# A change to a kernel

A Trainium2 kernel in raw Bass. Each change is traced through the code before it is run; then its result is given, and at the end why.

## The inputs

From the reference program:

~~~python
D_MODEL = 1024
BATCH = 1
SEQ = 512
DEPTH = 2
CHUNK = 64
N_META = 16
N_MIXERS = 2
ATTN_WINDOW = 128
WINDOW_CHUNKS = ATTN_WINDOW // CHUNK
HEAD_DIM = 64
N_Q_HEADS = D_MODEL // HEAD_DIM
N_KV_HEADS = N_Q_HEADS // 4
GQA_GROUP = N_Q_HEADS // N_KV_HEADS
Q_DIM = N_Q_HEADS * HEAD_DIM
KV_DIM = N_KV_HEADS * HEAD_DIM
QKV_DIM = Q_DIM + 2 * KV_DIM
GLA_HEADS = 4
GLA_KEY_DIM = D_MODEL // 2
GLA_VAL_DIM = D_MODEL
GLA_DK = GLA_KEY_DIM // GLA_HEADS
GLA_DV = GLA_VAL_DIM // GLA_HEADS
GLA_GATE_RANK = 16
GLA_TAU = 16.0
GLA_IN_DIM = 2 * GLA_KEY_DIM + 2 * GLA_VAL_DIM + GLA_GATE_RANK
N_GROUPS = 4
EXPERTS_PER_GROUP = 4
N_EXPERTS = N_GROUPS * EXPERTS_PER_GROUP
TOP_K = 2
D_EXPERT = D_MODEL // 4
DEEPNORM_ALPHA = (2 * DEPTH) ** 0.25
DEEPNORM_BETA = (8 * DEPTH) ** -0.25
LN_EPS = 1e-5
RMS_EPS = 1e-6
N_ATTN_LAYERS = (DEPTH + 1) // 2
N_GLA_LAYERS = DEPTH // 2
kernel_name = "hybrid_swa_sink_gla_hier_moe_deepnorm"
_drawn_inputs = setup_inputs
def setup_inputs(seed: int = 0) -> dict:
    key = jax.random.key(seed)
    ks = jax.random.split(key, 24)
    def w(k, shape, fan_in, gain=1.0):
        return jax.random.normal(k, shape, jnp.float32) * (fan_in ** -0.5) * gain
    na, ng = N_ATTN_LAYERS, N_GLA_LAYERS
    return {
        'x': jax.random.normal(ks[0], (BATCH, SEQ, D_MODEL), jnp.float32),
        'meta_tokens': jax.random.normal(ks[1], (N_META, D_MODEL), jnp.float32),
        'attn_w_in': w(ks[2], (na, D_MODEL, QKV_DIM), D_MODEL),
        'attn_sinks': 0.5 * jax.random.normal(ks[3], (na, N_Q_HEADS), jnp.float32),
        'attn_w_out': w(ks[4], (na, Q_DIM, D_MODEL), Q_DIM, DEEPNORM_BETA),
        'gla_w_in': w(ks[5], (ng, D_MODEL, GLA_IN_DIM), D_MODEL),
        'gla_w_gate_up': w(ks[6], (ng, GLA_GATE_RANK, GLA_KEY_DIM), GLA_GATE_RANK),
        'gla_b_gate': 0.1 * jax.random.normal(ks[7], (ng, GLA_KEY_DIM), jnp.float32),
        'gla_norm_g': 1.0 + 0.02 * jax.random.normal(ks[8], (ng, GLA_VAL_DIM), jnp.float32),
        'gla_w_out': w(ks[9], (ng, GLA_VAL_DIM, D_MODEL), GLA_VAL_DIM, DEEPNORM_BETA),
        'moe_w_group': w(ks[10], (DEPTH, D_MODEL, N_GROUPS), D_MODEL),
        'moe_b_group': 0.01 * jax.random.normal(ks[11], (DEPTH, N_GROUPS), jnp.float32),
        'moe_w_router': w(ks[12], (DEPTH, N_GROUPS, D_MODEL, EXPERTS_PER_GROUP), D_MODEL),
        'moe_b_router': 0.01 * jax.random.normal(ks[13], (DEPTH, N_GROUPS, EXPERTS_PER_GROUP), jnp.float32),
        'moe_w_gate': w(ks[14], (DEPTH, N_EXPERTS, D_MODEL, D_EXPERT), D_MODEL),
        'moe_w_up': w(ks[15], (DEPTH, N_EXPERTS, D_MODEL, D_EXPERT), D_MODEL),
        'moe_w_down': w(ks[16], (DEPTH, N_EXPERTS, D_EXPERT, D_MODEL), D_EXPERT, DEEPNORM_BETA),
        'ln_g': 1.0 + 0.02 * jax.random.normal(ks[17], (DEPTH, 2, D_MODEL), jnp.float32),
        'ln_b': 0.02 * jax.random.normal(ks[18], (DEPTH, 2, D_MODEL), jnp.float32),
    }
def setup_inputs(seed=0):
    import zlib
    import numpy as np
    out = dict(_drawn_inputs(seed))
    spreads = {}
    factors = {'attn_sinks': 6.341,
     'gla_b_gate': 4.829,
     'gla_norm_g': 8.0,
     'moe_b_group': 5.502,
     'moe_b_router': 8.0}
    for name, (base, spread) in spreads.items():
        noise = np.random.default_rng([zlib.crc32(name.encode()), seed]).standard_normal(out[name].shape)
        drawn = base * np.exp(spread * noise) if base else spread * noise
        out[name] = __import__('jax').numpy.asarray(drawn.astype(out[name].dtype))
    for name, factor in factors.items():
        out[name] = (out[name] * factor).astype(out[name].dtype)
    return out
~~~

## The kernel

This version passes the check below. Parts that the changes do not touch are left out, as marked.

~~~python
from contextlib import ExitStack
import concourse.bass as bass
from concourse import mybir
F32 = mybir.dt.float32
F32R = mybir.dt.float32r
BF16 = mybir.dt.bfloat16
I32 = mybir.dt.int32
U32 = mybir.dt.uint32
ALU = mybir.AluOpType
ACT = mybir.ActivationFunctionType
X = mybir.AxisListType.X
P = 128
D = 1024
KD = D // P
SEQ = 512
META = 16
L = SEQ + META
TILES = SEQ // P
MT = TILES
# ... lines 20 to 31 left out
NE = NG * EPG
FE = 256
KF = FE // P
# ... lines 35 to 43 left out
RING = 8
# ... lines 45 to 49 left out
U_MOE0 = 20
U_GL = U_MOE0 + 6 * NE
U_GV = U_GL + 9
U_GR = U_GV + 8
U_GO = U_GR + 8
U_MOE1 = U_GO + 8
U_END = U_MOE1 + 6 * NE
def build_trunk(nc, x, meta_tokens, attn_w_in, attn_sinks, attn_w_out, gla_w_in, gla_w_gate_up, gla_b_gate,
                gla_norm_g, gla_w_out, moe_w_group, moe_b_group, moe_w_router, moe_b_router, moe_w_gate,
                moe_w_up, moe_w_down, ln_g, ln_b, out):
    ctx = ExitStack()
    with ctx:
# ... lines 62 to 65 left out
        def scratch(name, shape):
            return nc.dram_tensor(name, shape, F32, kind="Internal").ap()
        h1_d = scratch("h1_d", (L, D))
        h2_d = scratch("h2_d", (L, D))
        h3_d = scratch("h3_d", (SEQ, D))
        r_d = scratch("r_d", (SEQ, D))
        y_d = [scratch(f"y{l}_d", (2 * L, D)) for l in range(2)]
        w_raw = sb("w_raw", [P, RING, UNIT], F32)
        w_hi = sb("w_hi", [P, RING, UNIT], F32R)
        w_lo = sb("w_lo", [P, RING, UNIT], F32R)
# ... lines 76 to 91 left out
        zrow = sb("zrow", [P, 2, D], F32)
        gb = sb("gb", [P, 2, D], F32)
# ... lines 94 to 115 left out
        xg = take(2 * D).rearrange("p (b n) -> p b n", b=2)
        sil = take(2 * FE).rearrange("p (b n) -> p b n", b=2)
        hid = take(2 * FE).rearrange("p (b n) -> p b n", b=2)
        rt = take(2048)
        hot_at = take(TILES * D + D)
        hot = hot_at.bitcast(BF16).rearrange("p (t e n) -> p t e n", t=TILES + 1, e=NE)
        ysb = hot_at[:, 0:2 * D].rearrange("p (b n) -> p b n", b=2)
        take(D)
        ov_gu = hot_at[:, 0:KD * 2 * FE].rearrange("p (k m c) -> p k m c", k=KD, m=2)
        ov_dn = hot_at[:, KD * 2 * FE:KD * 2 * FE + D]
        ov_dn2 = take(D)
# ... lines 127 to 131 left out
        ov_hT = take(KF * P).rearrange("p (f n) -> p f n", f=KF)
        ov_y = xg[:, 0, :]
        ov_xT = xg[:, 1, :].rearrange("p (k n) -> p k n", k=KD)
        ycomb = arena[:, ARENA - 4 * D:ARENA].rearrange("p (b k n) -> p b k n", b=2, k=2)
# ... lines 136 to 138 left out
        gv_at = take(TILES * D)
        gv = gv_at.rearrange("p (t n) -> p t n", t=TILES)
        la, lm, cb, eb, fb, scan0, gl_t = (gv_at[:, i * L:(i + 1) * L] for i in range(7))
        o_sb = take(D)
        vm = o_sb[0:META, :]
        state = take(GH * DV).rearrange("p (h n) -> p h n", h=GH)
        rbuf = take(D)
# ... lines 146 to 153 left out
        bank = ctx.enter_context(nc.psum_tensor("bank", [P, 8, 512], F32))
# ... lines 155 to 161 left out
        ps_h = bank[:, 1, 0:2 * P].rearrange("p (f n) -> p f n", f=KF)
        ps_rank = bank[:, 4, 0:(TILES + 2) * NE].rearrange("p (t e) -> p t e", e=NE)
        ps_tab = bank[:, 4, 256:256 + 3 * NE].rearrange("p (e c) -> p e c", c=3)
        raw_landed = [sem(f"raw_landed{s}") for s in range(RING)]
        hi_done = sem("hi_done")
        lo_done = sem("lo_done")
# ... lines 168 to 170 left out
        def unit_src(u):
# ... lines 172 to 181 left out
            if u < U_MOE0:
# ... lines 183 to 197 left out
        order = [MT] + list(range(TILES))
        steps = [(i, order[i], g) for i in range(len(order)) for g in range(NKV)]
        NS = len(steps)
        def rows(t):
            return META if t == MT else P
        def cols(t):
            return slice(t * P, t * P + rows(t))
        def blocks(t):
            return 1 if t == MT else 2
        def width(t):
            return META if t == MT else 2 * P
        tp_order = [("x", t) for t in order]
        for n in range(NS):
            tp_order.append(("p", n))
            if n % NKV == 1 and n >= 9:
# ... lines 213 to 226 stand in the diff
        tp_full = sem("tp_full")
        tp_hi = sem("tp_hi")
        tp_lo = sem("tp_lo")
        q_full = sem("q_full")
        q_out = sem("q_out")
        kv_full = sem("kv_full")
        v_out = sem("v_out")
        side_done = sem("side_done")
        s_full = sem("s_full")
        s_read = sem("s_read")
        front_done = sem("front_done")
        exp_done = sem("exp_done")
# ... lines 239 to 250 left out
        def per_layer(name):
            return [sem(f"{name}{l}") for l in range(2)]
        exp_asked = per_layer("exp_asked")
        exp_given = per_layer("exp_given")
        chosen = per_layer("chosen")
        rank_full = per_layer("rank_full")
        hot_ready = per_layer("hot_ready")
        tab_full = per_layer("tab_full")
        idx_ready = per_layer("idx_ready")
        gathered = [sem(f"gathered{b}") for b in range(2)]
        xt_full = sem("xt_full")
        x_hi_done = sem("x_hi_done")
        x_lo_done = sem("x_lo_done")
        gu_used = sem("gu_used")
        silu_done = sem("silu_done")
        mul_done = sem("mul_done")
        ht_full = sem("ht_full")
        h_hi_done = sem("h_hi_done")
        h_lo_done = sem("h_lo_done")
        dn_used = sem("dn_used")
# ... lines 271 to 277 stand in the diff
        ov_g = per_layer("ov_g")
        ov_s = per_layer("ov_s")
        ov_dve = per_layer("ov_dve")
        ov_pe = per_layer("ov_pe")
        ov_act = per_layer("ov_act")
        h2_tp = sem("h2_tp")
        h2_hi = sem("h2_hi")
        h2_lo = sem("h2_lo")
        gprm = sem("gprm")
        gb_ng = sem("gb_ng")
        glow_full = sem("glow_full")
        glow_out = sem("glow_out")
# ... lines 290 to 330 left out
        for t in range(TILES):
            if t >= 1:
                gtp_order.append(("o", t - 1))
            if t >= 2:
                gtp_order.append(("h", t - 2))
        gtp_order += [("o", TILES - 1), ("h", TILES - 2), ("h", TILES - 1)]
        gtp_at = {k: n for n, k in enumerate(gtp_order)}
        GM = TILES * GH
        def ub_wait(eng, m):
            if m // GH < TILES - 1:
                eng.wait_ge(ub_full, m + 1)
        def o_at(t):
# ... lines 343 to 348 stand in the diff
            for r in range(1, ROUNDS):
                with eng.If(n >= r):
                    if unroll:
                        for e in range(NE):
                            body(r, e)
                    else:
                        with eng.Fori(0, NE) as e:
                            body(r, e)
        def moe_tiles(l):
            return list(range(TILES)) + ([MT] if l == 0 else [])
        block = ctx.enter_context(nc.Block())
        @block.sync
        def _(sp):
            def load_unit(u):
                s = u % RING
                if u >= RING:
                    sp.wait_ge(lo_done, u - RING + 1)
                src, shape = unit_src(u)
                dst = w_raw[:, s, :]
                if shape:
                    n = shape[0] // 2
                    dst = dst.rearrange("p (k c) -> p k c", k=shape[0])[:, :, 0:src.shape[2]]
                    halves = [(dst[:, h * n:h * n + n, :], src[:, h * n:h * n + n, :]) for h in range(2)]
                else:
                    n = UNIT // 2
                    halves = [(dst[:, h * n:h * n + n], src[:, h * n:h * n + n]) for h in range(2)]
                for d, a in halves:
                    sp.dma_start(d, a).then_inc(raw_landed[s], 16)
            def load_gu(l, s, e, j, ready):
# ... lines 378 to 396 stand in the diff
            with nc.allow_non_contiguous_dma(reason="the low-rank gate's 16 columns"):
                for u in range(U_GL, U_MOE1):
                    load_unit(u)
            load_moe(1)
        @block.gpsimd
        def _(pool):
            def load_x(i):
                t = order[i]
                src = meta_tokens if t == MT else x[0][t * P:(t + 1) * P, :]
                return pool.dma_start(zrow[:rows(t), i % 2, :], src).then_inc(x_landed[i % 2], 16)
            load_x(0)
            load_x(1)
# ... lines 409 to 437 left out
            pool.dma_start(sink_b[:], attn_sinks.rearrange("a h -> (a h)").partition_broadcast(P)).then_inc(prm[0], 16)
# ... lines 439 to 441 left out
            for l in range(2):
# ... lines 443 to 448 left out
                pool.dma_start(b_rt[:, l, 0:NG], moe_b_group[l].partition_broadcast(P)).then_inc(prm[1], 16)
                pool.dma_start(b_rt[:, l, NG:], moe_b_router[l].rearrange("g e -> (g e)").partition_broadcast(P)
                               ).then_inc(prm[1], 16)
            pool.dma_start(gb[:, 0, :], ln_g[0, 0].partition_broadcast(P)).then_inc(prm[2], 16)
            pool.dma_start(gb[:, 1, :], ln_b[0, 0].partition_broadcast(P)).then_inc(prm[2], 16)
            pool.wait_ge(tp_full, len(order))
            for i in range(len(order)):
                if i >= 2:
                    pool.wait_ge(h_stored[i % 2], 16 * (i // 2))
                    pool.wait_ge(tp_full, tp_at[("h", i - 2)] + 1)
                t = order[i]
                src = meta_tokens if t == MT else x[0][t * P:(t + 1) * P, :]
                k = (len(order) + 1 - i % 2) // 2
# ... lines 462 to 469 stand in the diff
                        pool.wait_ge(xt_full, NE * l + b - 1)
                    pool.indirect_dma_start(xg[:, b % 2, :], None, src,
                                            bass.IndirectOffsetOnAxis(ap=idx[:, 0, b:b + 1].bitcast(U32), axis=0),
                                            bounds_check=src.shape[0] - 1, oob_is_err=False).then_inc(gathered[b % 2], 16)
                gather(0)
                gather(1)
                for b in range(NE):
                    if b + 2 < NE:
                        gather(b + 2)
                    pool.wait_ge(y_out, NE * l + b + 1)
                    pool.indirect_dma_start(y_d[l], bass.IndirectOffsetOnAxis(ap=idx[:, 1, b:b + 1].bitcast(U32),
                                                                              axis=0),
# ... lines 482 to 488 stand in the diff
                    pool.indirect_dma_start(ov_y, None, src,
                                            bass.IndirectOffsetOnAxis(ap=ov_idx[:, 0:1].bitcast(U32), axis=0),
                                            bounds_check=src.shape[0] - 1, oob_is_err=False).then_inc(ov_g[l], 16)
                    pool.wait_ge(ov_act[l], 4 * q + 4)
                    pool.indirect_dma_start(y_d[l], bass.IndirectOffsetOnAxis(ap=ov_idx[:, 1:2].bitcast(U32), axis=0),
                                            ov_y, None, bounds_check=2 * L - 1,
                                            oob_is_err=False).then_inc(ov_s[l], 16)
                    if e == NE - 1:
                        pool.wait_ge(ov_s[l], 16 * q + 16)
                further(pool, l, more, unroll=True)
                for n, t in enumerate(moe_tiles(l)):
# ... lines 500 to 503 left out
                    R = rows(t)
                    pool.dma_start(zrow[:R, n % 2, :], src[cols(t), :]).then_inc(comb_landed[n % 2][l], 16)
# ... lines 506 to 515 left out
            pool.dma_start(gb[:, 0, :], gla_norm_g[0].partition_broadcast(P)).then_inc(gb_ng, 16)
# ... lines 517 to 520 left out
            for c in range(2):
                src = (ln_g, ln_b)[c]
                pool.dma_start(gb[:, c, :], src[1, 0].partition_broadcast(P)).then_inc(gb_l3, 16)
# ... lines 524 to 544 left out
        def raw_unit(u):
            raw = w_raw[:, u % RING, :]
            return raw.rearrange("p (k f c) -> p f k c", k=KD, f=2) if u < U_K else raw
        def split_unit(w, u):
            s = u % RING
# ... lines 550 to 553 left out
        def unit_used(eng, u):
            if u < U_K:
                eng.wait_ge(q_full, 2 * (u // 2) + 2)
            elif u < U_V:
                eng.wait_ge(q_full, u + 1)
            elif u < U_AO:
                eng.wait_ge(kv_full, len(order))
            elif u < U_MOE0:
                eng.wait_ge(ao_used, u - U_AO + 1)
            elif u < U_GL:
                eng.wait_ge(dn_used, 2 * NE - (U_GL - 1 - u))
            elif u == U_GL:
                eng.wait_ge(glow_full, 1)
            elif u < U_GV:
                eng.wait_ge(qk_full, u - U_GL)
            elif u < U_GO:
                n = (u - U_GV) // 4
                eng.wait_ge(gv_full, (5, 10, 14, 18)[n])
            elif u < U_MOE1:
# ... lines 573 to 585 stand in the diff
            n = 1
            for d in shape:
                n *= d
            a = rt[:, rt_at[0]:rt_at[0] + n]
            rt_at[0] += n
            names = "abcd"[:len(shape)]
            if len(shape) > 1:
                a = a.rearrange(f"p ({' '.join(names)}) -> p {' '.join(names)}", **dict(zip(names, shape)))
            return a
        rt_lg = rt_take(RTW, NG + NE)
        rt_g = rt_take(RTW, 1)
        rt_a = rt_take(RTW, EPG)
# ... lines 598 to 624 left out
        def _(act):
# ... lines 626 to 632 left out
            def split_hi(u):
                s = u % RING
                act.wait_ge(raw_landed[s], 32 * (u // RING + 1))
                if u >= RING:
                    unit_used(act, u - RING)
                nc.scalar.activation(split_unit(w_hi, u), raw_unit(u), ACT.Copy).then_inc(hi_done, 1)
# ... lines 639 to 649 left out
            while u < RING:
# ... lines 651 to 667 left out
            def exps(n):
                i, t, g = steps[n]
                R, W = rows(t), width(t)
# ... lines 671 to 676 left out
            def copy_t(key, R, sub=None):
# ... lines 678 to 682 left out
                elif what == "h":
                    act.wait_ge(rt_full, k + 1)
                if sub:
                    src, dst = ps_t[0:META, 0::2, 0:R], tpose[0:META, 0::2, 0:R]
                else:
                    src, dst = ps_t[:, :, 0:R], tpose[:, :, 0:R]
                nc.scalar.activation(dst, src, ACT.Copy).then_inc(tp_hi, 1)
# ... lines 690 to 704 left out
                if n % NKV == 1 and n >= 9:
                    j = n // NKV - 2
                    store_h(act, j)
                    copy_t(("h", j), rows(order[j]))
            j = len(order) - 2
            rsqrt(ln_st[:, 13:14], ln_st[:, 14:15])
            store_h(act, j)
            for u in range(U_MOE0, U_MOE0 + RING):
                split_hi(u)
            copy_t(("h", j), P)
            rsqrt(ln_st[:, 13:14], ln_st[:, 14:15])
            store_h(act, j + 1)
# ... lines 717 to 726 stand in the diff
                NT = len(moe_tiles(l))
                for k in range(2):
                    act.wait_ge(exp_asked[l], k + 1)
# ... lines 730 to 753 stand in the diff
                    js = [j for j in range(6) if l == 0 or 8 + 6 * b + j < 6 * NE]
# ... lines 755 to 771 stand in the diff
                        rows_e = w[l].rearrange("e d f -> (e d) f")[bass.ds(e * D, D), :]
                        act.dma_start(ov_gu[:, :, m, :], rows_e.rearrange("(k p) c -> p k c", p=P)
                                      ).then_inc(ov_w[l], 16)
                    down = moe_w_down[l].rearrange("e f d -> (e f) d")
                    act.dma_start(ov_dn, down[bass.ds(e * FE, P), :]).then_inc(ov_w[l], 16)
                    act.dma_start(ov_dn2, down[bass.ds(e * FE + P, P), :]).then_inc(ov_w[l], 16)
                    act.wait_ge(ov_pe[l], 5 * q + 2)
                    nc.scalar.activation(ov_xT, ps_t[:, :, :], ACT.Copy).then_inc(ov_act[l], 1)
                    act.wait_ge(ov_pe[l], 5 * q + 3)
                    nc.scalar.activation(sil[:, 0, :], ps_gu[:, 0:FE], ACT.Silu).then_inc(ov_act[l], 1)
                    act.wait_ge(ov_pe[l], 5 * q + 4)
                    nc.scalar.activation(ov_hT, ps_h[:, :, :], ACT.Copy).then_inc(ov_act[l], 1)
# ... lines 784 to 797 left out
            moe_act(0, U_MOE0)
# ... lines 799 to 830 left out
            for c in range(4):
                for t in ([MT] if c < 2 else []) + list(range(TILES)):
                    n += 1
                    act.wait_ge(gv_full, n)
                    src = bank[:, 6 + n % 2, :]
                    if c < 2:
                        dst = vm[:, 512 * c:512 * c + 512] if t == MT else gv[:, t, 512 * c:512 * c + 512]
                        nc.scalar.activation(dst, src[:rows(t), :], ACT.Copy).then_inc(gv_out, 1)
                    else:
# ... lines 840 to 842 left out
                        nc.scalar.activation(r_piece(m), src, ACT.Silu).then_inc(gv_out, 1)
# ... lines 844 to 896 left out
            for u in range(U_MOE1, U_MOE1 + RING):
# ... lines 898 to 904 left out
            moe_act(1, U_MOE1)
# ... lines 906 to 908 left out
        def _(dve):
# ... lines 910 to 915 left out
            def split_lo(u):
                dve.wait_ge(hi_done, u + 1)
                nc.vector.tensor_tensor(split_unit(w_lo, u), raw_unit(u), split_unit(w_hi, u).bitcast(F32),
                                        ALU.subtract).then_inc(lo_done, 1)
# ... lines 920 to 937 left out
            while u < RING:
# ... lines 939 to 961 left out
            for i in range(len(order)):
                t = order[i]
                R = rows(t)
# ... lines 965 to 970 left out
                elif t + 1 < TILES:
# ... lines 972 to 1037 left out
            def norm(z, R, y, residual, ready):
# ... lines 1039 to 1050 left out
                mark(nc.vector.tensor_tensor(z, z, gb[:R, 0, :], ALU.mult))
                settle()
                ready(nc.vector.tensor_tensor(z, z, gb[:R, 1, :], ALU.add))
            def norm_attn(i):
                t = order[i]
                R = rows(t)
# ... lines 1057 to 1068 left out
            dve.wait_ge(prm[2], 32)
            for n in range(NS):
                back(n)
                if n >= 1:
                    o_split(n - 1)
                if n < 2:
                    split_lo(18 + n)
                if n + 2 < NS:
                    front(n + 2)
                if n % NKV == 3 and n >= 7:
                    norm_attn(n // NKV - 1)
            o_split(NS - 1)
# ... lines 1081 to 1090 stand in the diff
                shape = list(v.shape)
                mark(nc.vector.tensor_reduce(m, v, X, ALU.max))
                settle()
                mark(nc.vector.tensor_tensor(c, v, m.to_broadcast(shape), ALU.is_equal))
                settle()
                mark(nc.vector.tensor_tensor(c, c, rev4[:].unsqueeze(1).to_broadcast(shape), ALU.mult))
                settle()
                mark(nc.vector.tensor_reduce(rt_m[:, 0:shape[1], :], c, X, ALU.max))
                settle()
                mark(nc.vector.tensor_tensor(oh, c, rt_m[:, 0:shape[1], :].to_broadcast(shape), ALU.is_equal))
                settle()
            def moe_dve(l, u0, logits):
# ... lines 1103 to 1162 left out
                    for e in range(NE):
                        last = nc.vector.tensor_scalar(hot[:, n, e, :], slot_id[:], rt_rm[:, n, e:e + 1], None,
                                                       ALU.is_equal)
                    last.then_inc(hot_ready[l], 1)
                dve.wait_ge(tab_full[l], 1)
                tab = rt_q[:, 0:3, :].rearrange("p t (e c) -> p (t e c)", c=1).rearrange("p (e c) -> p e c", c=3)
                mark(nc.vector.tensor_copy(tab, ps_tab))
                settle()
                mark(nc.vector.tensor_tensor(tab[:, :, 1:2], tab[:, :, 0:1], tab[:, :, 1:2], ALU.add))
                settle()
                mark(nc.vector.tensor_scalar(idx[:, 0, :].unsqueeze(2), tab[:, :, 1:2], -1.0, None, ALU.add))
                nc.vector.scalar_tensor_tensor(out=idx[:, 1, :].unsqueeze(2), in0=tab[:, :, 1:2], scalar=-1.0,
# ... lines 1175 to 1188 stand in the diff
                        x_low(b + 1)
                    js = [j for j in range(6) if l == 0 or 8 + 6 * b + j < 6 * NE]
# ... lines 1191 to 1203 stand in the diff
                    def own(ins):
                        n_d[0] += 1
                        return ins.then_inc(ov_dve[l], 1)
                    def own_done():
                        dve.wait_ge(ov_dve[l], 9 * q + n_d[0])
                    own(nc.vector.tensor_copy(ov_rm[:, 0:NT].unsqueeze(2), rt_rm[:, w, bass.ds(e, 1)]))
                    own(nc.vector.tensor_copy(ov_ids[:, 0:NT, :].unsqueeze(2), ids[:, w, bass.ds(e, 1), :]))
                    own_done()
                    own(nc.vector.tensor_scalar(ov_rm[:, 0:NT], ov_rm[:, 0:NT], float(P * r), None, ALU.subtract))
                    own_done()
                    for n in range(NT):
                        last = nc.vector.tensor_scalar(ov_hot[:, n, :], slot_id[:], ov_rm[:, n:n + 1], None,
                                                       ALU.is_equal)
                    own(last)
                    dve.wait_ge(ov_pe[l], 5 * q + 1)
                    own(nc.vector.tensor_copy(ov_tab[:, 0:3], bank[:, 4, 256:259]))
                    own_done()
                    own(nc.vector.tensor_tensor(ov_tab[:, 1:2], ov_tab[:, 0:1], ov_tab[:, 1:2], ALU.add))
                    own_done()
                    own(nc.vector.tensor_scalar(ov_idx[:, 0:1], ov_tab[:, 1:2], -1.0, None, ALU.add))
                    own(nc.vector.scalar_tensor_tensor(out=ov_idx[:, 1:2], in0=ov_tab[:, 1:2], scalar=-1.0,
                                                       in1=ov_tab[:, 2:3], op0=ALU.add, op1=ALU.add))
                    dve.wait_ge(ov_act[l], 4 * q + 2)
# ... lines 1227 to 1233 stand in the diff
                    dve.wait_ge(comb_landed[n % 2][l], 48 * (n // 2 + 1))
                    mark(nc.vector.tensor_scalar(y[:, 0, :], y[:, 0, :], wgt[:R, n, 0:1], None, ALU.mult))
                    settle()
                    mark(nc.vector.scalar_tensor_tensor(out=y[:, 0, :], in0=y[:, 1, :], scalar=wgt[:R, n, 1:2],
                                                        in1=y[:, 0, :], op0=ALU.mult, op1=ALU.add))
                    settle()
                    def read(ins):
                        mark(ins)
                        settle()
                    norm(z, R, y[:, 0, :], read, lambda ins: ins.then_inc(h2_ready[l], 1))
                    if l == 0:
                        dve.wait_ge(h2_hi, n + 1)
# ... lines 1246 to 1248 left out
            moe_dve(0, U_MOE0, ps_r[:, 0:RTW * 20].rearrange("p (t e) -> p t e", e=20))
# ... lines 1250 to 1285 left out
            for c in range(4):
                if c >= 2:
                    for m in range(4 * c - 8, 4 * c - 4):
                        dve.wait_ge(gv_out, 11 + m)
                        nc.vector.tensor_tensor(r_piece(m), r_piece(m), gb[:, 0, 512 * (m // 4):512 * (m // 4) + 512],
# ... lines 1291 to 1379 left out
            for u in range(U_MOE1, U_MOE1 + RING):
# ... lines 1381 to 1385 left out
            moe_dve(1, U_MOE1, lg_sb[:, 0:TILES, :])
        @block.tensor
        def _(pe):
# ... lines 1389 to 1394 left out
            for i in range(len(order)):
                t = order[i]
                R = rows(t)
# ... lines 1398 to 1407 left out
            for f in range(10):
                if f < 8:
                    ua = 2 * (f // 2)
                    pe.wait_ge(lo_done, ua + 2)
                    def stat(w, k):
                        return w[:, ua % RING + f % 2, k * P:(k + 1) * P]
                else:
                    ua = U_K + f - 8
                    pe.wait_ge(lo_done, ua + 1)
                    def stat(w, k):
                        return w[:, ua % RING, k * P:(k + 1) * P]
# ... lines 1419 to 1426 left out
            pe.wait_ge(lo_done, U_V + 2)
            for i in range(len(order)):
# ... lines 1429 to 1431 left out
                for k in range(KD):
                    s = (U_V + k // 4) % RING
# ... lines 1434 to 1438 left out
            def scores(n):
                i, t, g = steps[n]
                R = rows(t)
# ... lines 1442 to 1453 left out
            def out_part(i, g):
# ... lines 1455 to 1458 left out
                for k in (2 * g, 2 * g + 1):
                    pe.wait_ge(lo_done, U_AO + k + 1)
                    s = (U_AO + k) % RING
# ... lines 1462 to 1470 left out
            def p_transpose(n):
                i, t, g = steps[n]
                R = rows(t)
# ... lines 1474 to 1481 left out
            def values(n):
                i, t, g = steps[n]
                R = rows(t)
# ... lines 1485 to 1498 left out
            def h_transpose(j):
                R = rows(order[j])
# ... lines 1501 to 1532 left out
            def moe_pe(l, u0):
# ... lines 1534 to 1539 left out
                        last = nc.tensor.matmul(ps_rank[:, n, :], (tri if m == n else ones)[:K, :], rt_Mb[:K, m, :],
                                                start=(m == 0), stop=(m == n))
                for m in range(NT):
                    K = rows(T[m])
                    last = nc.tensor.matmul(ps_rank[:, NT, :], ones[:K, :], rt_Mb[:K, m, :], start=(m == 0),
                                            stop=(m == NT - 1))
                last.then_inc(rank_full[l], 1)
                pe.wait_ge(hot_ready[l], NT)
                for e in range(NE):
                    for n in range(NT):
                        K = rows(T[n])
                        last = nc.tensor.matmul(ps_tab[:, e, :], hot[:K, n, e, :], ids[:K, n, e, :], start=(n == 0),
# ... lines 1552 to 1571 stand in the diff
                            last = three(ps_gu, xT_hi[:, k, c], xT_lo[:, k, c], w_hi[:, s, w], w_lo[:, s, w],
# ... lines 1573 to 1592 stand in the diff
                                         f == 0, f == KF - 1)
# ... lines 1594 to 1601 stand in the diff
                        down(b - 1, r)
                        r += 2
# ... lines 1604 to 1609 stand in the diff
                    pe.wait_ge(ov_dve[l], 9 * q + 4)
                    for n in range(NT):
                        K = rows(T[n])
                        last = nc.tensor.matmul(bank[:, 4, 256:259], ov_hot[:K, n, :], ov_ids[:K, n, :],
                                                start=(n == 0), stop=(n == NT - 1))
                    last.then_inc(ov_pe[l], 1)
                    pe.wait_ge(ov_g[l], 16 * q + 16)
                    for k in range(KD):
                        last = nc.tensor.transpose(ps_t[:, k, :], ov_y[:, k * P:(k + 1) * P], ident[:])
                    last.then_inc(ov_pe[l], 1)
                    pe.wait_ge(ov_act[l], 4 * q + 1)
                    pe.wait_ge(ov_w[l], 64 * q + 64)
# ... lines 1622 to 1626 left out
                    for f in range(KF):
# ... lines 1628 to 1630 left out
                    for f, dn in enumerate((ov_dn, ov_dn2)):
                        for h in range(2):
                            last = nc.tensor.matmul(ps_y[:, h, :], ov_hT[:, f, :], dn[:, 512 * h:512 * h + 512],
                                                    start=(f == 0), stop=(f == KF - 1))
                    last.then_inc(ov_pe[l], 1)
                further(pe, l, more)
            moe_pe(0, U_MOE0)
            for n, t in enumerate(moe_tiles(0)):
                R = rows(t)
# ... lines 1640 to 1646 left out
            pe.wait_ge(lo_done, U_GL + 1)
            for h in range(2):
                for k in range(KD):
                    c, s = slice(h * HALF, (h + 1) * HALF), U_GL % RING
# ... lines 1651 to 1656 left out
            for h in range(GH):
# ... lines 1658 to 1663 left out
                for i in range(2):
                    u = U_GL + 1 + 2 * h + i
                    pe.wait_ge(lo_done, u + 1)
                    if h:
                        pe.wait_ge((qd_done, dec_done)[i], h)
                    for c in range(2):
                        for k in range(KD):
                            w = slice(k * P, (k + 1) * P)
                            n = slice(c * HALF, (c + 1) * HALF)
                            last = three(bank[:, 2 + 2 * i + c, 0:HALF], w_hi[:, u % RING, w], w_lo[:, u % RING, w],
# ... lines 1674 to 1676 left out
            for q in range(4):
                pe.wait_ge(lo_done, U_GV + 4 * q + 4)
                for t in ([MT] if q < 2 else []) + list(range(TILES)):
# ... lines 1680 to 1682 left out
                    for k in range(KD):
                        s = (U_GV + 4 * q + k // 2) % RING
# ... lines 1685 to 1747 left out
            def g_out(t, ks):
# ... lines 1749 to 1752 left out
                for k in ks:
                    pe.wait_ge(lo_done, U_GO + k + 1)
                    s = (U_GO + k) % RING
# ... lines 1756 to 1761 left out
                    elif k == KD - 1:
# ... lines 1763 to 1791 left out
            moe_pe(1, U_MOE1)
INPUTS = ["x", "meta_tokens", "attn_w_in", "attn_sinks", "attn_w_out", "gla_w_in", "gla_w_gate_up", "gla_b_gate",
          "gla_norm_g", "gla_w_out", "moe_w_group", "moe_b_group", "moe_w_router", "moe_b_router", "moe_w_gate",
          "moe_w_up", "moe_w_down", "ln_g", "ln_b"]
def kernel(**inputs):
# ... lines 1797 to 1801 left out
    for name in INPUTS:
        a = np.ascontiguousarray(inputs[name])
        arrays[f"in_{name}_dram"] = a
        args.append(nc.dram_tensor(f"in_{name}_dram", a.shape, mybir.dt.from_np(a.dtype),
                                   kind="ExternalInput").ap())
    args.append(nc.dram_tensor("out_0_dram", (1, SEQ, D), F32, kind="ExternalOutput").ap())
# ... lines 1808 to 1810 left out
~~~

## The check

Each version is built for the chip and then run in the instruction-level simulator with its race detector on. The run must end, and the outputs must be finite and agree with the reference within bounds. A version can fail by a data race, a semaphore race, a deadlock, NaN or inf, wrong values, a read of memory that it has not written, or a refusal by the build. The simulator fills memory that was never written with NaN and refuses most reads of bytes that still belong to an earlier tile.

## Change 1, to the kernel above

~~~diff
--- before.py
+++ after.py
@@ -213,14 +213,8 @@
                 tp_order.append(("h", n // NKV - 2))
         tp_order += [("h", len(order) - 2), ("h", len(order) - 1)]
         tp_at = {k: n for n, k in enumerate(tp_order)}
-        def moe_stream():
-            out = [("gu", 0, j) for j in range(4)]
-            for b in range(NE + 1):
-                if b >= 1:
-                    out += [("dn", b - 1, f) for f in range(KF)]
-                if b + 1 < NE:
-                    out += [("gu", b + 1, j) for j in range(4)]
-            return out
+        def step_unit(b):
+            return 4 if b == 0 else 2 + 6 * b
         x_landed = [sem(f"x_landed{i}") for i in range(2)]
         cst = sem("cst")
         prm = [sem(f"prm{i}") for i in range(3)]
@@ -271,7 +265,6 @@
         y_out = sem("y_out")
         y_stored = [sem(f"y_stored{b}") for b in range(2)]
         comb_landed = [per_layer(f"comb_landed{b}_") for b in range(2)]
-        gb_landed = per_layer("gb_landed")
         h2_ready = per_layer("h2_ready")
         h2_stored = [per_layer(f"h2_stored{b}_") for b in range(2)]
         ov_w = per_layer("ov_w")
@@ -343,6 +336,22 @@
             return o_sb if t == 0 else gv[:, t - 1, :]
         def r_piece(m):
             return zrow[:, (m % 4) // 2, 512 * (m % 2):512 * (m % 2) + 512]
+        turn = [0]
+        def B(b):
+            return b + 4 * turn[0]
+        def B2(b):
+            return b // 2 + 2 * turn[0]
+        Y_COUNT = 16 + 16 * NE // 2
+        def moe_steps(eng, step):
+            step(0)
+            step(1)
+            with eng.Fori(0, (NE - 4) // 4) as it:
+                turn[0] = it
+                for b in range(2, 6):
+                    step(b)
+                turn[0] = 0
+            step(NE - 2)
+            step(NE - 1)
         def further(eng, l, body, unroll=False):
             eng.wait_ge(idx_ready[l], 1)
             n = eng.value_load(rounds[0:1, 0:1], min_val=0, max_val=ROUNDS - 1)
@@ -378,19 +387,33 @@
                 sp.wait_ge(lo_done, ready)
                 dst = w_raw[:, s, :].rearrange("p (k m c) -> p k m c", k=2, m=2)
                 for m, w in enumerate((moe_w_gate, moe_w_up)):
-                    src = w[l, e, 2 * j * P:(2 * j + 2) * P, :] if isinstance(e, int) else \
-                        w[l].rearrange("e d f -> (e d) f")[bass.ds(e * D + 2 * j * P, 2 * P), :]
+                    src = w[l].rearrange("e d f -> (e d) f")[bass.ds(e * D + 2 * j * P, 2 * P), :]
                     sp.dma_start(dst[:, :, m, :], src.rearrange("(k p) c -> p k c", p=P)).then_inc(raw_landed[s], 16)
             def load_dn(l, s, e, f, ready):
                 sp.wait_ge(lo_done, ready)
+                down = moe_w_down[l].rearrange("e f d -> (e f) d")
                 for h in range(2):
-                    src = moe_w_down[l, e, f * P:(f + 1) * P, h * 512:h * 512 + 512]
+                    src = down[bass.ds(e * FE + f * P, P), h * 512:h * 512 + 512]
                     sp.dma_start(w_raw[:, s, h * 512:h * 512 + 512], src).then_inc(raw_landed[s], 16)
             def load_moe(l):
-                u = (U_MOE0, U_MOE1)[l]
-                for kind, b, j in moe_stream():
-                    (load_gu if kind == "gu" else load_dn)(l, u % RING, b, j, u - RING + 1)
-                    u += 1
+                u0 = (U_MOE0, U_MOE1)[l]
+                def load(kind, b, j, r):
+                    kind(l, (u0 + r) % RING, B(b), j, u0 + r - RING + 1 + 24 * turn[0])
+                def step(b):
+                    r = step_unit(b)
+                    if b:
+                        for f in range(KF):
+                            load(load_dn, b - 1, f, r)
+                            r += 1
+                    if b + 1 < NE:
+                        for j in range(4):
+                            load(load_gu, b + 1, j, r)
+                            r += 1
+                for j in range(4):
+                    load(load_gu, 0, j, j)
+                moe_steps(sp, step)
+                for f in range(KF):
+                    load(load_dn, NE - 1, f, step_unit(NE) + f)
             for u in range(U_MOE0):
                 load_unit(u)
             load_moe(0)
@@ -462,8 +485,8 @@
                 pool.dma_start(zrow[:rows(t), i % 2, :], src).then_inc(x_landed[i % 2], 16)
             def moe_pool(l, src, before):
                 before()
-                pool.dma_start(gb[:, 0, :], ln_g[l, 1].partition_broadcast(P)).then_inc(gb_landed[l], 16)
-                pool.dma_start(gb[:, 1, :], ln_b[l, 1].partition_broadcast(P)).then_inc(gb_landed[l], 16)
+                pool.dma_start(gb[:, 0, :], ln_g[l, 1].partition_broadcast(P)).then_inc(y_stored[0], 16)
+                pool.dma_start(gb[:, 1, :], ln_b[l, 1].partition_broadcast(P)).then_inc(y_stored[1], 16)
                 pool.wait_ge(idx_ready[l], 1)
                 def gather(b):
                     if b >= 2:
@@ -482,7 +505,7 @@
                                             ysb[:, b % 2, :], None, bounds_check=2 * L - 1,
                                             oob_is_err=False).then_inc(y_stored[b % 2], 16)
                 for b in range(2):
-                    pool.wait_ge(y_stored[b], 8 * NE * l + 16 * NE // 2)
+                    pool.wait_ge(y_stored[b], Y_COUNT * (l + 1))
                 def more(r, e):
                     q = e + NE * (r - 1)
                     pool.wait_ge(ov_dve[l], 9 * q + 8)
@@ -573,13 +596,13 @@
                 eng.wait_ge(go_used, u - U_GO + 1)
         def ahead_used(eng, l, b, j):
             if j >= 4:
-                eng.wait_ge(gu_used, 4 * NE * l + 4 * (b + 1) + j - 3)
-            elif isinstance(b, int) and b == 0:
+                eng.wait_ge(gu_used, 4 * NE * l + 4 * B(b) + j + 1)
+            elif b == 0:
                 eng.wait_ge(gu_used, 4 * NE * l + j + 1)
             elif j >= 2:
-                eng.wait_ge(dn_used, 2 * NE * l + 2 * b + j - 3)
+                eng.wait_ge(dn_used, 2 * NE * l + 2 * B(b) + j - 3)
             else:
-                eng.wait_ge(gu_used, 4 * NE * l + 4 * b + j + 3)
+                eng.wait_ge(gu_used, 4 * NE * l + 4 * B(b) + j + 3)
         RTW = TILES + 1
         rt_at = [0]
         def rt_take(*shape):
@@ -717,10 +740,10 @@
             copy_t(("h", j + 1), P)
             for b in range(2):
                 act.wait_ge(h_stored[b], 16 * ((len(order) + 1 - b) // 2))
-            def hi_ahead(l, u0, b, c, j):
-                r = RING + 6 * c + j
+            def hi_ahead(l, u0, b, j):
+                r = RING + 6 * b + j
                 s = (u0 + r) % RING
-                act.wait_ge(raw_landed[s], 32 * ((u0 + r) // RING + 1) + 24 * (b - c))
+                act.wait_ge(raw_landed[s], 32 * ((u0 + r) // RING + 1) + 96 * turn[0])
                 ahead_used(act, l, b, j)
                 nc.scalar.activation(w_hi[:, s, :], w_raw[:, s, :], ACT.Copy).then_inc(hi_done, 1)
             def moe_act(l, u0):
@@ -730,24 +753,23 @@
                     e = rt_exp(k, NT)
                     nc.scalar.activation(e, e, ACT.Exp).then_inc(exp_given[l], 1)
                 def x_high(b):
-                    act.wait_ge(xt_full, NE * l + b + 1)
+                    act.wait_ge(xt_full, NE * l + B(b) + 1)
                     c = slice((b % 2) * P, (b % 2) * P + P)
                     nc.scalar.activation(xT_hi[:, :, c], ps_t[:, :, :], ACT.Copy).then_inc(x_hi_done, 1)
                 def y_evac(b):
-                    act.wait_ge(dn_used, 2 * NE * l + 2 * b + 2)
-                    if b >= 2:
-                        act.wait_ge(y_stored[b % 2], 8 * NE * l + 16 * (b // 2))
+                    act.wait_ge(dn_used, 2 * NE * l + 2 * B(b) + 2)
+                    act.wait_ge(y_stored[b % 2], 16 + Y_COUNT * l + 16 * B2(b))
                     nc.scalar.activation(ysb[:, b % 2, :].rearrange("p (h n) -> p h n", h=2), ps_y[:, :, :],
                                          ACT.Copy).then_inc(y_out, 1)
                 def h_high(b):
-                    act.wait_ge(ht_full, NE * l + b + 1)
+                    act.wait_ge(ht_full, NE * l + B(b) + 1)
                     c = slice((2 + b % 2) * P, (3 + b % 2) * P)
                     nc.scalar.activation(xT_hi[:, 0:KF, c], ps_h[:, :, :], ACT.Copy).then_inc(h_hi_done, 1)
                 x_high(0)
-                for b in range(NE):
-                    act.wait_ge(gu_used, 4 * NE * l + 4 * b + 4)
+                def step(b):
+                    act.wait_ge(gu_used, 4 * NE * l + 4 * B(b) + 4)
                     if b >= 2:
-                        act.wait_ge(mul_done, NE * l + b - 1)
+                        act.wait_ge(mul_done, NE * l + B(b) - 1)
                     nc.scalar.activation(sil[:, b % 2, :], ps_gu[:, 0:FE], ACT.Silu).then_inc(silu_done, 1)
                     if b + 1 < NE:
                         x_high(b + 1)
@@ -755,17 +777,18 @@
                     if b == NE - 1:
                         js = [j for j in js if j < 4]
                     for j in js[0:3]:
-                        hi_ahead(l, u0, b, b % 4, j)
+                        hi_ahead(l, u0, b, j)
                     if b:
                         y_evac(b - 1)
                     for j in js[3:4]:
-                        hi_ahead(l, u0, b, b % 4, j)
+                        hi_ahead(l, u0, b, j)
                     h_high(b)
                     for j in js[4:6]:
-                        hi_ahead(l, u0, b, b % 4, j)
+                        hi_ahead(l, u0, b, j)
+                moe_steps(act, step)
                 y_evac(NE - 1)
                 for b in range(2):
-                    act.wait_ge(y_stored[b], 8 * NE * (l + 1))
+                    act.wait_ge(y_stored[b], Y_COUNT * (l + 1))
                 def more(r, e):
                     q = e + NE * (r - 1)
                     for m, w in enumerate((moe_w_gate, moe_w_up)):
@@ -1081,10 +1104,10 @@
             for u in range(U_MOE0, U_MOE0 + RING):
                 split_lo(u)
             norm_attn(len(order) - 1)
-            def lo_ahead(u0, b, c, j):
-                r = RING + 6 * c + j
+            def lo_ahead(u0, b, j):
+                r = RING + 6 * b + j
                 s = (u0 + r) % RING
-                dve.wait_ge(hi_done, u0 + r + 1 + 6 * (b - c))
+                dve.wait_ge(hi_done, u0 + r + 1 + 24 * turn[0])
                 nc.vector.tensor_tensor(w_lo[:, s, :], w_raw[:, s, :], w_hi[:, s, :].bitcast(F32),
                                         ALU.subtract).then_inc(lo_done, 1)
             def first_max(v, m, c, oh):
@@ -1175,14 +1198,14 @@
                                                in1=tab[:, :, 2:3], op0=ALU.add, op1=ALU.add).then_inc(idx_ready[l], 1)
                 def x_low(b):
                     c = slice((b % 2) * P, (b % 2) * P + P)
-                    dve.wait_ge(x_hi_done, NE * l + b + 1)
+                    dve.wait_ge(x_hi_done, NE * l + B(b) + 1)
                     nc.vector.tensor_tensor(xT_lo[:, :, c], ps_t[:, :, :], xT_hi[:, :, c].bitcast(F32),
                                             ALU.subtract).then_inc(x_lo_done, 1)
                 x_low(0)
-                for b in range(NE):
-                    dve.wait_ge(silu_done, NE * l + b + 1)
+                def step(b):
+                    dve.wait_ge(silu_done, NE * l + B(b) + 1)
                     if b >= 2:
-                        dve.wait_ge(ht_full, NE * l + b - 1)
+                        dve.wait_ge(ht_full, NE * l + B(b) - 1)
                     nc.vector.tensor_tensor(hid[:, b % 2, :], sil[:, b % 2, :], ps_gu[:, FE:2 * FE],
                                             ALU.mult).then_inc(mul_done, 1)
                     if b + 1 < NE:
@@ -1191,13 +1214,14 @@
                     if b == NE - 1:
                         js = [j for j in js if j < 4]
                     for j in js[0:4]:
-                        lo_ahead(u0, b, b % 4, j)
-                    dve.wait_ge(h_hi_done, NE * l + b + 1)
+                        lo_ahead(u0, b, j)
+                    dve.wait_ge(h_hi_done, NE * l + B(b) + 1)
                     c = slice((2 + b % 2) * P, (3 + b % 2) * P)
                     nc.vector.tensor_tensor(xT_lo[:, 0:KF, c], ps_h[:, :, :], xT_hi[:, 0:KF, c].bitcast(F32),
                                             ALU.subtract).then_inc(h_lo_done, 1)
                     for j in js[4:6]:
-                        lo_ahead(u0, b, b % 4, j)
+                        lo_ahead(u0, b, j)
+                moe_steps(dve, step)
                 def more(r, e):
                     q = e + NE * (r - 1)
                     n_d = [0]
@@ -1227,7 +1251,8 @@
                     own(nc.vector.tensor_tensor(hid[:, 0, :], sil[:, 0, :], ps_gu[:, FE:2 * FE], ALU.mult))
                     dve.wait_ge(ov_s[l], 16 * q + 16)
                 further(dve, l, more)
-                dve.wait_ge(gb_landed[l], 32)
+                for b in range(2):
+                    dve.wait_ge(y_stored[b], Y_COUNT * (l + 1))
                 for n, t in enumerate(T):
                     R = rows(t)
                     z, y = zrow[:R, n % 2, :], ycomb[:R, n % 2]
@@ -1552,20 +1577,20 @@
                                                 stop=(n == NT - 1))
                 last.then_inc(tab_full[l], 1)
                 def x_turn(b):
-                    pe.wait_ge(gathered[b % 2], 8 * NE * l + 16 * (b // 2 + 1))
-                    if not (isinstance(b, int) and b == 0):
-                        pe.wait_ge(x_lo_done, NE * l + b)
+                    pe.wait_ge(gathered[b % 2], 8 * NE * l + 16 * (B2(b) + 1))
+                    if b:
+                        pe.wait_ge(x_lo_done, NE * l + B(b))
                     for k in range(KD):
                         last = nc.tensor.transpose(ps_t[:, k, :], xg[:, b % 2, k * P:(k + 1) * P], ident[:])
                     last.then_inc(xt_full, 1)
                 def gate_up(b, r):
-                    pe.wait_ge(x_lo_done, NE * l + b + 1)
+                    pe.wait_ge(x_lo_done, NE * l + B(b) + 1)
                     if b:
-                        pe.wait_ge(mul_done, NE * l + b)
+                        pe.wait_ge(mul_done, NE * l + B(b))
                     c = slice((b % 2) * P, (b % 2) * P + P)
                     for j in range(4):
                         s = (u0 + r + j) % RING
-                        pe.wait_ge(lo_done, u0 + r + j + 1)
+                        pe.wait_ge(lo_done, u0 + r + j + 1 + 24 * turn[0])
                         for i in range(2):
                             k = 2 * j + i
                             w = slice(512 * i, 512 * i + 512)
@@ -1573,20 +1598,20 @@
                                          k == 0, k == KD - 1)
                         last.then_inc(gu_used, 1)
                 def h_turn(b):
-                    pe.wait_ge(mul_done, NE * l + b + 1)
+                    pe.wait_ge(mul_done, NE * l + B(b) + 1)
                     if b:
-                        pe.wait_ge(h_lo_done, NE * l + b)
+                        pe.wait_ge(h_lo_done, NE * l + B(b))
                     for f in range(KF):
                         last = nc.tensor.transpose(ps_h[:, f, :], hid[:, b % 2, f * P:(f + 1) * P], ident[:])
                     last.then_inc(ht_full, 1)
                 def down(b, r):
-                    pe.wait_ge(h_lo_done, NE * l + b + 1)
+                    pe.wait_ge(h_lo_done, NE * l + B(b) + 1)
                     if b:
-                        pe.wait_ge(y_out, NE * l + b)
+                        pe.wait_ge(y_out, NE * l + B(b))
                     c = slice((2 + b % 2) * P, (3 + b % 2) * P)
                     for f in range(KF):
                         s = (u0 + r + f) % RING
-                        pe.wait_ge(lo_done, u0 + r + f + 1)
+                        pe.wait_ge(lo_done, u0 + r + f + 1 + 24 * turn[0])
                         for h in range(2):
                             w = slice(512 * h, 512 * h + 512)
                             last = three(ps_y[:, h, :], xT_hi[:, f, c], xT_lo[:, f, c], w_hi[:, s, w], w_lo[:, s, w],
@@ -1594,8 +1619,8 @@
                         last.then_inc(dn_used, 1)
                 x_turn(0)
                 gate_up(0, 0)
-                for b in range(NE):
-                    r = 4 if b == 0 else 8 + 6 * (b - 1)
+                def step(b):
+                    r = step_unit(b)
                     if b + 1 < NE:
                         x_turn(b + 1)
                     if b:
@@ -1604,6 +1629,7 @@
                     h_turn(b)
                     if b + 1 < NE:
                         gate_up(b + 1, r)
+                moe_steps(pe, step)
                 down(NE - 1, 6 * NE - 2)
                 def more(r, e):
                     q = e + NE * (r - 1)
~~~

### Trace

**Step 1. The hunks in order.**
- `moe_stream` goes; `step_unit(b)` (4 for b=0, else 2+6b) is added.
- `gb_landed` is removed.
- `turn`, `B`, `B2`, `Y_COUNT`, `moe_steps` are added: steps 0, 1, an `eng.Fori` over four steps, then 14 and 15.
- SP: `load_gu` and `load_dn` use `bass.ds`; `load_moe` computes ring slots of `w_raw`, `lo_done` thresholds and `raw_landed[s]`.
- Pool: the `gb` loads now increment `y_stored[0]` and `y_stored[1]`; end waits use `Y_COUNT`.
- `ahead_used`, `hi_ahead`, `lo_ahead`: thresholds through `B` and `turn`.
- ACT, DVE, PE: the step bodies move into `moe_steps`; DVE waits on `y_stored` in place of `gb_landed`.

**Step 2. The loop's range.** NE = 16, so `Fori(0, 3)`. With it=0 the steps are 2..5, with it=1 they are 6..9, with it=2 they are 10..13. Then 14 and 15 are static with `turn[0] = 0`. All sixteen run once, and the parity `b % 2` survives because 4·it is even. Tests such as `if b` and `if b + 1 < NE` give the same answer for the local b (2..5) and the real one (2..13).

**Step 3. Expressions as operands.** Could a wait on a loop expression be new? `further` already runs `eng.Fori(0, NE) as e` with waits like `4 * q + 1`, and it takes `bass.ds(e * D, D)` sources. An integer start in `bass.ds` is the same slice. Row e·256 + f·128 of `down` is expert e's row f·128, so the source is right.

**Step 4. `y_stored` with the `gb` load on it.** `Y_COUNT` = 16 + 128 = 144: one `gb` load and eight scatters per parity. `y_evac(0)` waits for 16 in layer 0, so the `gb` load has landed before `y_out` rises, and pool issues scatter 0 only after `wait_ge(y_out, 1)`. `y_evac(2)` waits for 16 + 16·1 = 32, which is `gb` plus scatter 0. At it=1, local b=1 is step 5: `B2(1)` = 0 + 2 = 2, so 48, which is `gb` plus scatters 1 and 3. The last of parity 1, block 15, waits for 16 + 112 = 128, then the end waits for 144. Layer 1 starts at 144 and needs 160 first. Each threshold has one set of increments that can meet it, since each next scatter follows the `y_out` behind the wait. DVE's new wait for 144 on both covers both `gb` loads, so the removed `gb_landed` wait is replaced.

**Step 5. `hi_ahead` and `lo_ahead`.** Four steps take 24 units, 3 per ring slot, 32 each: 96 per turn. For b=6 (local 2, it=1), j=0, layer 0: r = 8+12 = 20, unit 40, slot 0, threshold 32·6+96 = 288. The real unit is 64, slot 0, 32·9 = 288. Agrees. `lo_ahead` adds 24 per turn to `hi_done`, also right. `ahead_used` with j>=4: the old 4(b+1)+j-3 equals 4b+j+1.

**Step 6. PE.** For b=1, r = 8: `down(0, 8)`, then r = 10 for `gate_up(2, 10)`. For b=2, r=14. The old 8+6(b-1) equals 2+6b. The closing call is `down(NE - 1, 6 * NE - 2)`, that is r = 94 and 95.

**Step 7. SP, the first and middle trips.** gu(0) takes r 0..3. Step 0 starts at 4: gu(1) at 4..7. Step 1 starts at 8: dn(0) at 8, 9; gu(2) at 10..13. Step 6 (local 2, it=1) starts at 14+24 = 38, and 2+36 = 38. The thresholds carry `24 * turn[0]`. Steps 14 and 15: r=86 gives dn(13) at 86, 87 and gu(15) at 88..91; r=92 gives dn(14) at 92, 93.

**Step 8. SP, the last two loads.** Step 15 loads no gate/up unit, so dn(15) belongs at r = 94, 95, where the old stream had it and where PE reads it. The line is `load(load_dn, NE - 1, f, step_unit(NE) + f)`, and `step_unit(16)` = 2+96 = 98. So r = 98 and 99.

In layer 0, u0 = 20. The right slots are 114 % 8 = 2 and 115 % 8 = 3. The code writes slots 118 % 8 = 6 and 7, after `lo_done` reaches 20+98-7 = 111 and then 112. Unit 110, the former occupant of slot 6, has been split by then, so that reader is safe.

**Step 9. What SP issues next.** `load_unit` from U_GL = 20+96 = 116 follows. Unit 116 waits for `lo_done` 109, unit 117 for 110, unit 118 for 118-8+1 = 111. All are already met by the wait for 112. Unit 118 goes to slot 6, the slot that dn(15) f=0 was just sent to; unit 119 (wait 112) goes to slot 7, on top of f=1.

Does anything order them? SP has not waited on `raw_landed[6]`, and 111 counts the split of unit 110, older than both writes. Both are DMAs from one queue, and the Trainium skill's DMA page says later descriptors may finish writing before earlier ones and only a completion semaphore orders dependent DMAs. So two writes to `w_raw[:, 6, :]` stand unordered. `unit_src` for 118 is not printed, but it fills that slot's `w_raw` from its start, as `load_unit` shows.

**Step 10. Afterwards.** ACT at b=14, j=2 has r = 94, slot 2, and waits `raw_landed[2]` >= 32·15 = 480. Slot 2 received units 2, 10, ..., 106: fourteen loads, 448. The next load there is unit 122, waiting for `lo_done` 115, which needs unit 114's split behind ACT's stuck wait. With `lo_done` halted at 114, SP stops at unit 122. That is a certain hang, but later: SP issues 118 and 119 as soon as `lo_done` is 112, before ACT's stuck wait matters.

**Step 11. Weighing.** One wrong index, `step_unit(NE)` where 94 is due, gives two consequences. The unordered write pair on slots 6 and 7 occurs on every schedule and comes first. The hang on `raw_landed[2]` follows if the race is not reported. The forecast is a data race on `w_raw`, with the deadlock as the next most likely report.

Verdict before the run: it fails with a data race (chance of passing: 3 in 100).

### Result

The version failed with a data race.

~~~text
RaceCondition: Single-core race (core 0)
WRITE(w_raw) without proper synchronization with prior op WRITE(w_raw) that updates raw_landed6 to 464, but this WRITE only waited on raw_landed6 >= 448. Both are SDMA packets (numbered per (queue, engine) ring, over the whole run, in the order their producers registered them): prior is packets on HWDGE queue of SP (qSPDynamicHW) engines 0,1,2,3,4,5,6,7,8,9,10,11,12,13,14,15 (#228 on engine 0); current is packets on HWDGE queue of SP (qSPDynamicHW) engines 0,1,2,3,4,5,6,7,8,9,10,11,12,13,14,15 (#236 on engine 0): same ring (engine 0), but no packet from #228 up to (not including) #236 carries  [cut]
Prior Instruction I-490 :  SP DMACopy wait:S[lo_done]>=111 out=[dt.float32@w_raw_set+6144:[[8192, 128], [1, 512]]] in=[dt.float32@in_moe_w_down_dram_set+3932160:[[1024, 128], [1, 512]]] queue=qSPDynamicHW mode=Copy oob_is_err=True cce_op=AluOpType.bypass single_packet=False ant_dge_precooked=True  update:S[raw_landed6]+=16
Current Instruction I-502 :  SP DMACopy wait:S[lo_done]>=111 out=[dt.float32@w_raw_set+6144:[[8192, 128], [128, 4], [1, 128]]] in=[dt.float32@in_gla_w_in_dram_set+512:[[3088, 128], [395264, 4], [1, 128]]] queue=qSPDynamicHW mode=Copy oob_is_err=True cce_op=AluOpType.bypass single_packet=False ant_dge_precooked=True  update:S[raw_landed6]+=16
~~~

## Trying a fix

Step 8 found it: `step_unit(NE) + f` gives 98. The prior write is dn(15) f=0, sent to slot 6 (offset 6144) after `lo_done` 111; the current write is unit 118. Fourteen loads make 448, the prior half makes 464. The repair must supply 94 and 95. The message is cut.

~~~diff
--- before.py
+++ after.py
@@ -414,5 +414,5 @@
                 moe_steps(sp, step)
                 for f in range(KF):
-                    load(load_dn, NE - 1, f, step_unit(NE) + f)
+                    load(load_dn, NE - 1, f, 6 * NE - 2 + f)
             for u in range(U_MOE0):
                 load_unit(u)
~~~

In layer 0 the last loads become units 114 and 115, in slots 2 and 3 after `lo_done` 107 and 108, so `raw_landed[2]` reaches the 480 that ACT awaits. Unit 118 then follows unit 110 in slot 6 after its split. Layer 1 uses the same formula and gets the same cure. The loop thresholds and the `y_stored` counts agree when recounted; what remains is a fault in layer 1 that the early stop hid. Chance of passing: 90 in 100.

The patched version passed the check.

The run confirms the cure: with 94 and 95 both layers end and the outputs agree, though nothing was run on a chip. No order is added, and the loop, the shared `step_unit` and the `y_stored` merge all stay, so nothing is given up. The forecast's "what remains is a fault in layer 1" holds only as a risk; the run found none.

## Why change 1 failed

The deciding rule, from the message and the Trainium skill's DMA page, is that a write after an earlier write on one ring is not ordered; a wait on the earlier one's completion count orders them. Before the change, `u += 1` gave each load the next index. A chip is harmed too: either write may land last, and by the code slot 2 never gets its weights, so ACT waits forever (not run).

The trace in hindsight. The forecast was right, by the real cause. Steps 8 and 9 decided it, and both hold. The result settles the doubt left in step 9 about unit 118: I-502 writes slot 6 from its start, 4·128 values per partition out of `gla_w_in`, although `unit_src` is not printed. The hang in step 10 recounts (480 wanted, 448 given, unit 122 needing `lo_done` 115 with 114 reached) but was not seen in a run, since the race stopped the version first. The patched version does not have it: units 114 and 115 enter slots 2 and 3, and it ran to the end.

To carry over. When a running unit counter is replaced by a formula per step, evaluate the formula for pieces issued after the last step and compare slot and index with the consumer's; step 15 lacks the four loads that the formula assumes.
